# A change to a kernel

A Trainium2 kernel in raw Bass. Each change is traced through the code before it is run; then its result is given, and at the end why.

## The inputs

From the reference program:

~~~python
D_MODEL = 1024
BATCH = 1
SEQ = 256
DEPTH = 2
N_MIXERS = 2
GRID_W = 64
S5_WIDTH = D_MODEL // 2
S5_GROUP = 16
S5_STATE = 64
S5_GROUPS = S5_WIDTH // S5_GROUP
DT_MIN = 1e-3
DT_MAX = 1e-1
N_HEADS = 16
HEAD_DIM = D_MODEL // N_HEADS
WIN_ROWS_MAX = 8
WIN_COLS = 16
Q_COL_BLOCK = 16
COL_BAND = Q_COL_BLOCK + WIN_COLS
N_COL_BLOCKS = GRID_W // Q_COL_BLOCK
N_GROUPS = 4
EXPERTS_PER_GROUP = 8
TOP_K_IN_GROUP = 2
EXPERT_FF = D_MODEL // 4
PLE_DIM = 256
N_S5_LAYERS = (DEPTH + 1) // 2
N_NAT_LAYERS = DEPTH // 2
RMS_EPS = 1e-6
MASK_VALUE = -1e30
kernel_name = "hybrid_s5_natten_hmoe_encoder"
~~~

The reference program's inputs, by name, type and shape:

~~~text
x: float32 [1, 256, 1024]
p: float32 [2, 1, 256, 256]
norm_mix: float32 [2, 1024]
norm_ffn: float32 [2, 1024]
norm_ple: float32 [2, 1024]
s5_w_in: float32 [1, 1024, 512]
s5_lam_re: float32 [1, 2, 32, 64]
s5_lam_im: float32 [1, 2, 32, 64]
s5_log_dt: float32 [1, 2, 32]
s5_b_re: float32 [1, 2, 32, 64, 16]
s5_b_im: float32 [1, 2, 32, 64, 16]
s5_c_re: float32 [1, 2, 32, 16, 64]
s5_c_im: float32 [1, 2, 32, 16, 64]
s5_d: float32 [1, 512]
s5_w_out: float32 [1, 512, 2048]
nat_w_qkv: float32 [1, 1024, 3072]
nat_q_norm: float32 [1, 64]
nat_k_norm: float32 [1, 64]
nat_rpb: float32 [1, 16, 15, 31]
nat_w_o: float32 [1, 1024, 1024]
moe_w_group: float32 [2, 1024, 4]
moe_b_group: float32 [2, 4]
moe_w_expert: float32 [2, 1024, 32]
moe_b_expert: float32 [2, 32]
moe_w_gate: float32 [2, 4, 8, 1024, 256]
moe_w_up: float32 [2, 4, 8, 1024, 256]
moe_w_down: float32 [2, 4, 8, 256, 1024]
ple_w_proj: float32 [2, 256, 1024]
ple_w_gate: float32 [2, 1024, 1024]
~~~

## The kernel

This version passes the check below. Parts that the changes do not touch are left out, as marked.

~~~python
import math
from contextlib import ExitStack
import concourse.bass as bass
from concourse import mybir
F32 = mybir.dt.float32
F32R = mybir.dt.float32r
U32 = mybir.dt.uint32
I32 = mybir.dt.int32
ALU = mybir.AluOpType
ACT = mybir.ActivationFunctionType
AX = mybir.AxisListType
P = 128
D = 1024
T = 256
TT = T // P
KD = D // P
EPS = 1e-6
SG, SH, SP_ = 32, 16, 64
SW = SG * SH
L = 8
NC_ = T // L
NH, HD, GW, ROWS = 16, 64, 64, 4
WR, WC = 8, 16
QB, BAND = 16, 32
KB = BAND * ROWS
BAND_AT = (0, 8, 24, 32)
HPAIRS = NH // 2
MASKV = -1e30
NG, EG = 4, 8
NE = NG * EG
FF = 256
CAP = 64
# ... lines 33 to 35 left out
NP = NE // 2
# ... lines 37 to 40 left out
def bc(ap, axis, n):
    dims = [list(d) for d in ap.ap]
    dims.insert(axis, [0, n])
    return bass.AP(ap.tensor, ap.offset, dims)
def tokens(ap, t):
    (step, _), rest = list(ap.ap[0]), [list(d) for d in ap.ap[1:]]
    return bass.AP(ap.tensor, ap.offset + BAND * t * step, [[step, BAND], [GW * step, ROWS]] + rest)
def program(nc, I, out):
    ctx = ExitStack()
    with ctx:
        sems = {}
        def S(name):
            if name not in sems:
                sems[name] = ctx.enter_context(nc.semaphore(name))
            return sems[name]
        base = 16512
        addr = [base]
        def at(name, shape, dtype, off):
            return nc.alloc_sbuf_tensor_at(name, shape, dtype, offset=off)
# ... lines 60 to 67 left out
        ident = new("ident", [P, P])
# ... lines 69 to 89 left out
        A_H = A0 + 8192
        hhi = at("hhi", [P, TT, KD, P], F32R, A_H)
        hlo = at("hlo", [P, TT, KD, P], F32R, A_H + 8192)
        A_XG = A_H + 16384
        xg = at("xg", [P, KD, 2 * T], F32, A_XG)
        xw = at("xw", [P, 2, KD, 2 * CAP], F32, A_H + 8192)
        hT = at("hT", [P, KD, T], F32, A_XG)
        A_HI = A_XG + 32768
        A_O = A_HI + 32768
# ... lines 99 to 101 left out
        A_S = A_O + 8192
        rows = at("rows", [P, 10, P], F32, A_S)
# ... lines 104 to 110 left out
        A_W = A_S + 2048 + 4096
# ... lines 112 to 115 left out
        A_R = A_W + 5632
        RS = 6144
        assert A_R + 4 * RS * 4 <= 229368
        ring = [at(f"ring{s}", [P, RS], F32, A_R + s * RS * 4) for s in range(4)]
        ring += [at(f"ring{4 + s}", [P, RS], F32, A_XG + 16384 + s * RS * 4) for s in range(2)]
        S_OV = 3
        PS = ctx.enter_context(nc.psum_tensor("PS", [P, 8, 512], F32))
        HR, VARIANTS = NH * (2 * WR - 1), WC + 1 + 8 + 7
        bias_d = nc.dram_tensor("bias_d", (VARIANTS, HR, BAND), F32, kind="Internal").ap()
        rows_d = [nc.dram_tensor(f"rows_d{i}", (10, P), F32, kind="Internal").ap() for i in range(2)]
# ... lines 126 to 130 left out
        items = []
# ... lines 132 to 134 left out
        IT = {}
# ... lines 136 to 138 left out
        moe_item = []
# ... lines 140 to 162 left out
        IT["ple"].append(ple_items(1))
        prev, nth, last, cnt = [], [], {}, {}
        for n, (s, _) in enumerate(items):
            prev.append(last.get(s))
            last[s] = n
            cnt[s] = cnt.get(s, 0) + 1
            nth.append(cnt[s])
        chunks = [(n, c) for n in (IT["ple"][0][0], IT["ple"][0][2]) for c in range(4)]
        chunks += [(IT["qkv"][w], c) for w, c in ((0, 0), (0, 1), (1, 0), (1, 1), (0, 2), (0, 3), (1, 2), (1, 3))]
        chunks += [(IT["qkv"][w], c) for w in range(2, 6) for c in range(4)]
        chunks += [(n, c) for n in (IT["ple"][1][0], IT["ple"][1][2]) for c in range(4)]
        place = {nc_: m for m, nc_ in enumerate(chunks)}
        done = {IT["w_in"]: ("u_done", 1)}
        done.update({n: ("glu_done", 4) for n in IT["w_out"]})
        for i in range(2):
            done.update({moe_item[i] + e: ("gu_done", NP * i + e // 2 + 1) for e in range(NE)})
            done.update({n: ("split_done", place[n if (n, 3) in place else IT["ple"][i][0], 3] + 1)
                         for n in IT["ple"][i]})
# ... lines 181 to 188 stand in the diff
            for e in range(NE):
# ... lines 190 to 195 stand in the diff
            eng.wait_ge(down_loaded[items[n][0] // 2], 32 * nth_moe[n])
        XG_BANKS = (1, 2, 3, 5)
        V_BANK = (0, 5, 0, 2)
        block = ctx.enter_context(nc.Block())
        gains = [I["norm_mix"][0], I["norm_ffn"][0], I["norm_ple"][0],
                 I["norm_mix"][1], I["norm_ffn"][1], I["norm_ple"][1]]
# ... lines 202 to 206 left out
        gain_of.update({n: 6 for n in IT["ple"][1]})
        def pieces(n):
# ... lines 209 to 216 stand in the diff
        s5hT = at("s5hT", [P, KD, T], F32, A_H)
        uT = at("uT", [P, SW // P, L, NC_], F32, A_H)
        us = at("us", [P, SG, NC_], F32, A_H + 4096)
        vS = at("vS", [P, 8, 2, P], F32, A_O)
        braw = at("braw", [P, SP_, SH], F32, A_H + 8192)
# ... lines 222 to 228 stand in the diff
        mask = at("mask", [P, P], F32, A_S + 4096)
        lam = at("lam", [SG, 2, 2, SP_], F32, O1)
# ... lines 231 to 250 left out
        colsT = at("colsT", [10, P], F32, A_W + 2048)
# ... lines 252 to 279 left out
        den = at("den", [P, TT], F32, A_W + 3680)
# ... lines 281 to 289 stand in the diff
        qkw = at("qkw", [P, 2], F32, A_W + 1024)
        qT = at("qT", [P, NH // 2, T], F32, A_R + 16384)
# ... lines 292 to 299 stand in the diff
        rr = at("rr", [P, 4, 2 * TT], F32, A_W + 1184)
        hTh = at("hTh", [P, KD, T], F32R, A_XG)
# ... lines 302 to 312 left out
        oh_ov = at("oh_ov", [P, TT, CAP], F32, A_S)
# ... lines 314 to 321 left out
        def overflow_flag(eng, i):
            eng.wait_ge(S("many_ready"), i + 1)
            return eng.value_load(many[0:1, 0:1], min_val=0, max_val=2 * T)
        def overflow(eng, flag, body, first=None, last=None):
            with eng.If(flag > 0):
                if first:
                    first()
                with eng.Fori(0, NOV) as n:
                    body(n)
                if last:
                    last()
        SB = (0, 6)
        def load_router(eng, i):
            eng.dma_start(wr[:, :, 0:NG], blocks(I["moe_w_group"][i])).then_inc(S(f"router_loaded{i}"), 16)
            eng.dma_start(wr[:, :, 8:], blocks(I["moe_w_expert"][i])).then_inc(S(f"router_loaded{i}"), 16)
            eng.dma_start(rbias[:, 0:NG], bc(I["moe_b_group"][i], 0, P)).then_inc(S(f"router_loaded{i}"), 16)
            eng.dma_start(rbias[:, 8:], bc(I["moe_b_expert"][i], 0, P)).then_inc(S(f"router_loaded{i}"), 16)
        def seq(eng, sem):
# ... lines 340 to 344 left out
            def link(ins):
                eng.wait_ge(sem, mark(ins))
# ... lines 347 to 351 left out
        def _(sp):
            def load(n):
                s, parts = items[n]
                if prev[n] is not None:
                    name, value = done[prev[n]]
                    sp.wait_ge(S(name), value)
                for j, (c, src) in enumerate(parts):
                    w = math.prod(src.shape) // P
                    dst = ring[s][:, c:c + w]
# ... lines 361 to 382 stand in the diff
                    sp.wait_ge(S("d_done"), 2 * (NP * i + (e - 6) // 2) + 2)
                sp.dma_start(ring[s][:, 4096:6144], down_[1]).then_inc(down_loaded[s // 2], 16)
# ... lines 385 to 393 left out
            sp.dma_start(gain_s[:, :], bc(gains[0], 0, P)).then_inc(S("gain_s_loaded"), 16)
# ... lines 395 to 403 left out
            sp.dma_start(bias_d.rearrange("v a n -> (v a n)").rearrange("(p a n) -> p a n", p=P, a=4),
                         bc(blank[:, 0:blank_n], 1, 4)).then_inc(S("bias_blank"), 16)
            sp.wait_ge(S("uT_half"), 2)
            sp.wait_ge(S("uT_half"), 2)
            sp.dma_start(ud.rearrange("(k p) t -> p k t", p=P),
                         uT[:, :, :, :].rearrange("p k s c -> p k (s c)")).then_inc(S("ud_written"), 16)
            sp.wait_ge(S("ud_written"), 16)
            uv = ud.rearrange("(g h) (s c) -> s h g c", h=SH, s=L)
            for s in range(L):
# ... lines 413 to 418 stand in the diff
            load(IT["w_out"][1])
# ... lines 420 to 424 left out
            for v in range(15):
                c = v if v < 8 else v + 1
# ... lines 427 to 464 stand in the diff
                          I["moe_w_up"][i].rearrange("g j (p k) n -> p (g j) (k n)", k=KD),
                          I["moe_w_down"][i].rearrange("g j (p k) n -> p (g j) (k n)", k=2)]
                def more(n):
# ... lines 468 to 478 left out
                overflow(sp, overflow_flag(sp, i), more, lambda: sp.sem_inc(S(f"ov_free{i}"), 1),
# ... lines 480 to 483 left out
            for n in range(4):
                c, t = divmod(n, 2)
                cs = slice(512 * c, 512 * c + 512)
                sp.wait_ge(S("x_piece"), pieces(6) + n + 1)
# ... lines 488 to 490 left out
        def _(pool):
            link, _ = seq(pool, S("pool_own"))
# ... lines 493 to 498 left out
            pool.memset(blank[:, :], MASKV).then_inc(S("blank_ready"), 1)
# ... lines 500 to 521 left out
            def router_gain(i):
# ... lines 523 to 533 stand in the diff
            ct0, ct1 = sc[5][:, :, :], ctab[:, :, :]
            link(pool.tensor_scalar(t8, pq[:, 2], float(L), None, ALU.mult))
# ... lines 536 to 542 left out
            for n in range(8):
                q, c = divmod(n % 4, 2)
                g0 = slice(16 * q, 16 * q + 16)
                dst = (s5W if n < 4 else s5V)[:, c, g0]
# ... lines 547 to 561 left out
            pool.wait_ge(S("T1_ready"), SG // 4)
# ... lines 563 to 569 left out
                    .then_inc(S("vectors_loaded"), 16)
# ... lines 571 to 577 stand in the diff
            router_gain(1)
            norm_pow(3)
            pool.wait_ge(S("x_piece"), pieces(4))
# ... lines 581 to 587 left out
            def qk_pow(w):
                pool.wait_ge(S("qms_ready"), w + 1)
# ... lines 590 to 593 left out
            def bias_load(j):
# ... lines 595 to 599 left out
                for rq in range(ROWS):
                    for c0, c1, v0 in spans:
                        src = bass.AP(bias_d.tensor, (v0 * HR + WR - 1 - rq) * BAND,
                                      [[HR * BAND, c1 - c0], [(2 * WR - 1) * BAND, NH], [1, KB]])
                        pool.dma_start(bias_rows(t, s_, rq, c0, c1), src).then_inc(S("bias_loaded"), 16)
# ... lines 605 to 607 left out
            pool.wait_ge(S("qk_T"), 8)
            for n in range(2):
# ... lines 610 to 612 left out
                for j in (1, 2):
                    a = ROWS * BAND_AT[j]
# ... lines 615 to 621 stand in the diff
            link, _ = seq(ac, S("act_own"))
# ... lines 623 to 627 left out
            def piece_sq(n, m):
                c, t = divmod(m, 2)
                ac.wait_ge(S("x_piece"), pieces(n) + m + 1)
                ac.wait_ge(S("ss_ready"), TT + pieces(n) + m - 1)
                ac.activation(junk[:, m % 2, :], x[:, t, 512 * c:512 * c + 512], ACT.Square, accum_out=ss[:, n % 2, m:m + 1])\
                    .then_inc(S("ss_ready"), 1)
            def piece_evict(n, m):
                c, t = divmod(m, 2)
                ac.wait_ge(S("x_T"), pieces(n) + m + 1)
# ... lines 637 to 792 left out
            def moe(i):
# ... lines 794 to 804 left out
                for p in range(NP):
# ... lines 806 to 812 left out
                    if p == 2:
                        flag = overflow_flag(ac, i)
# ... lines 815 to 819 left out
                def more(n):
# ... lines 821 to 833 left out
            def ple(i):
# ... lines 835 to 868 left out
            def qkv_evict(w):
# ... lines 870 to 872 left out
                dst = qk[:, 0, 8 * w:8 * w + 8, :].rearrange("p a d -> p (a d)") if w < 4 else \
                    vt[:, 0, 512 * (w - 4):512 * (w - 4) + 512]
                ac.activation(dst, PS[:, 2 * (w % 2), :], ACT.Copy, scale=rstd[:, 1, 0:1]).then_inc(S("qkv_a"), 1)
            def square(w):
                ac.wait_ge(S("qkv_a"), w + 1)
                ac.wait_ge(S("qkv_d"), w + 1)
                if w >= 2:
                    ac.wait_ge(S("qms_ready"), w - 1)
                ac.activation(sq[:, w % 2], qk[:, :, 8 * w:8 * w + 8, :], ACT.Square).then_inc(S("sq_ready"), 1)
            def q_evict(w):
                for t in range(TT):
                    ac.wait_ge(S("qk_T"), 2 * w + t + 1)
# ... lines 885 to 902 left out
            ac.activation(warm[:, :], ones[:, 0:1], ACT.Exp)
# ... lines 904 to 910 stand in the diff
                if i >= 2:
                    ac.wait_ge(S("pv_done"), i - 1)
# ... lines 913 to 926 left out
        def _(ve):
# ... lines 928 to 1110 left out
            for n in range(4):
# ... lines 1112 to 1114 left out
                xs = x[:, t, 512 * c:512 * c + 512]
# ... lines 1116 to 1118 left out
            def route(i):
# ... lines 1120 to 1173 left out
                for r in range(1, T // CAP):
                    dst = pr1[:, :, :] if r == 1 else val[:, :, :]
# ... lines 1176 to 1196 left out
                ve.tensor_copy(colsT[:, :], PS[0:10, 7, 0:P]).then_inc(S("colsT_ready"), 1)
# ... lines 1198 to 1215 left out
            def gate(i, p):
                ve.wait_ge(S("silu_ready"), NP * i + p + 1)
                stt(act[:, p % 2], act[:, p % 2], wslot[:, p % 2, 0:1],
                    PS[:, 0, FF:2 * FF].rearrange("p (f k) -> p k f", k=2), ALU.mult, ALU.mult)\
                    .then_inc(S("act_ready"), 1)
# ... lines 1221 to 1226 left out
            def moe(i):
                stats(1 + 3 * i)
                link(ve.memset(mz[:, 0, :], 0.0))
                route(i)
                token_weights(i)
                cols_evict(i)
                ts(many[:, :], PS[0:1, 4, 0:1], 1.0, None, ALU.min).then_inc(S("many_ready"), 1)
                ve.wait_ge(S("rows_loaded"), 16 * (i + 1))
                slot_weights(i, 0)
                for p in range(NP):
                    if p:
                        actT_evict(i, p - 1)
                    gate(i, p)
# ... lines 1240 to 1243 left out
                    select(i, p)
                    if p == 2:
# ... lines 1246 to 1263 stand in the diff
                        for t in range(TT):
                            if j == 0:
                                ts(oh_ov[:, t, :], iota_slot[:, 0:CAP], slot[:, 0, t:t + 1], None, ALU.is_equal)\
                                    .then_inc(name("vector"), 1)
# ... lines 1268 to 1282 stand in the diff
                    ve.wait_ge(name("tensor"), n * 4 + 3)
                    ve.tensor_copy(actTo[:, :, :].rearrange("p k j -> p (k j)"), PS[:, 3, 0:2 * CAP])\
                        .then_inc(name("vector"), 1)
# ... lines 1286 to 1299 stand in the diff
                ve.wait_ge(S("sg_ready"), 4 * i + n + 1)
                link(tt(sg[b][:, :], sg[b][:, :], PS[:, n, :], ALU.mult))
                xs = x[:, t, 512 * c:512 * c + 512]
                tt(xs, xs, sg[b][:, :], ALU.add).then_inc(S("x_piece"), 1)
            def ple(i):
                ga, _, gb = IT["ple"][i]
# ... lines 1306 to 1337 left out
            def qkv_evict(w):
# ... lines 1339 to 1341 left out
                dst = qk[:, 1, 8 * w:8 * w + 8, :].rearrange("p a d -> p (a d)") if w < 4 else \
# ... lines 1343 to 1376 left out
            def scores(i):
# ... lines 1378 to 1380 left out
                ve.wait_ge(S("s_done"), i + 1)
# ... lines 1382 to 1397 stand in the diff
            for i in range(HPAIRS + 3):
                if i < HPAIRS:
# ... lines 1400 to 1406 left out
            def wo_add(n):
                c, t = divmod(n, 2)
                ve.wait_ge(S("wo_done"), n + 1)
                xs = x[:, t, 512 * c:512 * c + 512]
                tt(xs, xs, PS[:, 4 + n, :], ALU.add).then_inc(S("x_piece"), 1)
# ... lines 1412 to 1421 left out
        def _(pe):
            mm = pe.matmul
# ... lines 1424 to 1432 left out
            def piece_T(n, m):
# ... lines 1434 to 1441 left out
                for j in range(4):
                    o_ = 512 * c + P * j
# ... lines 1444 to 1499 left out
            def weights_T(n):
# ... lines 1501 to 1503 left out
                for gg in range(2):
                    for c in range(2):
                        o_ = 256 * gg + 128 * c
# ... lines 1507 to 1509 left out
            def inputs(m):
# ... lines 1511 to 1522 left out
                ins.then_inc(S("v_done"), 1)
            def inputs_T(m):
                pe.wait_ge(S("vS_ready"), m + 1)
                pe.wait_ge(S("cT_ready"), 2)
                for b in (2 * m, 2 * m + 1):
                    for c in range(2):
                        ins = pe.transpose(PS[:, 4 + 2 * c + b // 4, P * (b % 4):P * (b % 4) + P], vS[:, b, c],
                                           ident[:, :])
                ins.then_inc(S("v_T"), 1)
            for n in range(8):
                weights_T(n)
            pe.wait_ge(S("us_loaded"), 16 * L)
            inputs(0)
            inputs(1)
            for n in range(8, 12):
                weights_T(n)
# ... lines 1539 to 1546 left out
            def outputs(b, lhs, rhs, first, last):
                for j in range(4):
                    g = 4 * b + j
                    ins = mm(PS[NC_ * j:NC_ * j + NC_, 6 + b // 4, P * (b % 4):P * (b % 4) + P], lhs(j, b), rhs(g),
# ... lines 1551 to 1561 stand in the diff
            pe.wait_ge(S("prod_ready"), 8)
            for n in range(SG // 4):
                pe.wait_ge(S("sum_ready"), 6 + 2 * (n // (SG // 8)))
# ... lines 1565 to 1567 left out
                for gg in range(4):
                    for c in range(2):
                        for d in range(2):
# ... lines 1571 to 1574 left out
                            if (gg, c) == (3, 1):
                                ins.then_inc(S("T_done"), 1)
# ... lines 1577 to 1583 stand in the diff
                    outputs(b, lambda j, b_: sc[n][:, 4 * b_ + j, :],
                            lambda g: s5V[:, w // 2, g].rearrange("p l h -> p (l h)"), False, w == 3)
# ... lines 1586 to 1595 left out
            for n in range(4):
                c, t = divmod(n, 2)
                if n >= 2:
                    pe.wait_ge(S("x_piece"), n - 1)
                for k in range(4):
# ... lines 1601 to 1607 left out
                    for w in range(2):
                        wv = ring[w][:, 0:4 * D].rearrange("p (k n) -> p k n", k=4)
                        ins = mm(PS[:, 4 + 2 * (n % 2) + w, :], yT[4][:, k, P * t:P * t + P],
                                 wv[:, k, 512 * c:512 * c + 512], start=k == 0, stop=k == 3)
                ins.then_inc(S("glu_done"), 1)
            router_last(0)
            def gather(i, k):
# ... lines 1615 to 1623 left out
                ins.then_inc(S("xg_written"), 1)
            def cols_T(i):
# ... lines 1626 to 1656 stand in the diff
                for k in range(2):
                    ins = pe.transpose(PS[:, 1, P * k:P * k + P], act[:, p % 2, k, :], ident[:, :])
                ins.then_inc(S("act_T"), 1)
            def down(i, p, n):
                wd = []
                for h_ in range(2):
                    it = moe_item[i] + 2 * p + h_
                    if n == 0 and h_ == 0:
                        down_arrived(pe, it)
                    wd.append(ring[items[it][0]][:, 4096:6144].rearrange("p (k n) -> p k n", k=2))
                if n == 0:
                    pe.wait_ge(S("actT_ready"), NP * i + p + 1)
                    if NP * i + p:
# ... lines 1670 to 1675 left out
            def combine(i, p):
                pe.wait_ge(S("selT_ready"), NP * i + p + 1)
                for n in range(2):
# ... lines 1679 to 1684 left out
                    if (p, n) == (NP - 1, 0):
                        ins.then_inc(S("comb_first"), 1)
                ins.then_inc(S("comb_done"), 1)
            def p_transposes(i):
# ... lines 1689 to 1691 left out
                pe.wait_ge(S("act_ready"), NP * (i + 1))
# ... lines 1693 to 1702 left out
            def moe(i):
# ... lines 1704 to 1710 left out
                mm(PS[:, 0, TT * NE:(TT + 1) * NE], ones[:, :], cm[:, :], start=True, stop=True).then_inc(S("pos_done"), 1)
# ... lines 1712 to 1714 left out
                for k in range(KD):
# ... lines 1716 to 1726 stand in the diff
                    if p:
                        down(i, p - 1, 0)
                        down(i, p - 1, 1)
                    if p == 2:
                        flag = overflow_flag(pe, i)
# ... lines 1732 to 1738 left out
                proj(i, 1)
# ... lines 1740 to 1749 stand in the diff
                    for t in range(TT):
                        mm(PS[0:CAP, 1, T:T + 1], oh_ov[:, t, :], wtok[:, t, bass.ds(n % NE, 1)],
                           start=t == 0, stop=t == 1)
                    for t in range(TT):
                        ins = mm(PS[0:CAP, 1, T + 1:T + 2], oh_ov[:, t, :], wtok[:, t, NE:NE + 1],
                                 start=t == 0, stop=t == 1)
# ... lines 1756 to 1785 stand in the diff
                    proj(i, 1)
                overflow(pe, flag, more, last=proj_again)
            def ple(i):
                ga, _, gb = IT["ple"][i]
# ... lines 1790 to 1820 left out
            def qk_T(w):
# ... lines 1822 to 1830 left out
            def scores(i):
# ... lines 1832 to 1841 left out
                for j in range(4):
                    t, s_ = divmod(j, 2)
                    k0 = ROWS * BAND_AT[j]
# ... lines 1845 to 1848 left out
                ins.then_inc(S("s_done"), 1)
            def prob_T(i):
                pe.wait_ge(S("prob_ready"), i + 1)
                if i:
                    pe.wait_ge(S("probT_ready"), i)
                else:
# ... lines 1855 to 1861 stand in the diff
                pe.wait_ge(S(f"v_bands{i // (HPAIRS // 2)}"), 64)
# ... lines 1863 to 1869 left out
                ins.then_inc(S("pv_done"), 1)
# ... lines 1871 to 1882 left out
            def wo_mm(c, t, k):
                wv = ring[items[IT["wo"][c]][0]][:, 0:4096].rearrange("p (k n) -> p k n", k=KD)
# ... lines 1885 to 1933 left out
~~~

## The check

Each version is built for the chip and then run in the instruction-level simulator with its race detector on. The run must end, and the outputs must be finite and agree with the reference within bounds. A version can fail by a data race, a semaphore race, a deadlock, NaN or inf, wrong values, a read of memory that it has not written, or a refusal by the build. The simulator fills memory that was never written with NaN and refuses most reads of bytes that still belong to an earlier tile. The race detector takes semaphore waits and drains, with what follows from them, as order. Queue order serves between TensorE's matmuls and transposes, except in the row-tile case below; on another engine it does not order a compute instruction's write after an earlier compute instruction's read, whatever the distance. It also counts as data races, when nothing orders them, two engines on one PSUM bank and 32-partition quadrant, reads included; two matmuls from different row tiles of one tiling mode into one bank and quadrant; and two Pool instructions in which different Q7 cores both read or both write the same 16 partitions, the cores being counted from each operand's start partition. A wait on an engine's compute instruction covers its earlier compute instructions. Most reads of SBUF or PSUM bytes last written under another tensor's name are refused, padding included.

## Change 1, to the kernel above

~~~diff
--- before.py
+++ after.py
@@ -181,8 +181,6 @@
         done.update({n: ("split_done", place[n, 3] + 1) for n in IT["qkv"]})
         done.update({n: ("wo_done", 2 * c + 2) for c, n in enumerate(IT["wo"])})
         loaded = [S(f"slot_loaded{s}") for s in range(6)]
-        PARTS = ((0, 2), (2, 4), (4, KD))
-        part_loaded = [[S(f"part_loaded{n}_{m}") for m in range(2)] for n in range(2)]
         down_loaded = [S(f"down_loaded{s}") for s in range(3)]
         nth_moe, cnt_ = {}, {}
         for i in range(2):
@@ -190,6 +188,8 @@
                 s_ = items[moe_item[i] + e][0]
                 cnt_[s_] = cnt_.get(s_, 0) + 1
                 nth_moe[moe_item[i] + e] = cnt_[s_]
+        gate6 = at("gate6", [P, KD * FF], F32, A_O)
+        EARLY = 6
         def arrived(eng, n):
             eng.wait_ge(loaded[items[n][0]], 48 * nth[n])
         def down_arrived(eng, n):
@@ -209,8 +209,8 @@
             return 4 * (n - 1)
         O1 = A_R + RS * 4
         A_T = A_R + 2 * RS * 4
-        s5W = at("s5W", [P, 2, SG, L, SH], F32, A_XG)
-        s5V = at("s5V", [P, 2, SG, L, SH], F32, A_HI)
+        s5W = at("s5W", [P, 2, SG, L, SH], F32, A_HI)
+        s5V = at("s5V", [P, 2, SG, L, SH], F32, A_XG)
         s5WT = at("s5WT", [P, SG, 2, P], F32, A_T)
         tmp = [at(f"tmp{n}", [P, SG // 2, L, SH], F32, A_T + 32768 + 8192 * n) for n in range(2)]
         s5T = [at("s5T0", [P, SG, P], F32, A_T + 32768), at("s5T1", [P, SG, P], F32, A_T)]
@@ -222,7 +222,7 @@
         bbar = at("bbar", [P, 2, SG, SH], F32, A_H + 12288)
         stab = at("stab", [P, SG, NC_], F32, A_H + 8192)
         ctab = at("ctab", [P, SG, NC_], F32, A_W)
-        blank = at("blank", [P, 512], F32, A_HI + 32768 - 2048)
+        blank = at("blank", [P, 512], F32, A_XG + 32768 - 2048)
         dec = at("dec", [P, SG, NC_], F32, O1 + 16384)
         craw = at("craw", [P, 2, 4, 2, SP_], F32, A_R + 16384)
         cT = at("cT", [P, 2, SG, SH], F32, A_R + 16384 + 4096)
@@ -281,9 +281,9 @@
         pr1 = at("pr1", [P, 2, TT], F32, A_W + 3712)
         past = at("past", [P, 1], F32, A_W + 3744)
         qk = at("qk", [P, TT, 2 * NH, HD], F32, A_HI)
-        vt = at("vt", [P, TT, D], F32, A_HI + 16384)
+        vt = at("vt", [P, TT, D], F32, A_HI + 24576)
         vb = at("vb", [P, 2, D], F32, A_HI)
-        sq = at("sq", [P, 2, TT, 8, HD], F32, A_HI + 24576)
+        sq = at("sq", [P, 2, TT, 8, HD], F32, A_HI + 16384)
         qss = at("qss", [P, TT, 2 * NH], F32, A_W)
         qms = at("qms", [P, TT, 2 * NH], F32, A_W + 256)
         qrs = at("qrs", [P, TT, 2 * NH], F32, A_W + 512)
@@ -292,8 +292,8 @@
         kT = at("kT", [P, NH // 2, T], F32, A_R + RS * 4 + 16384)
         oT = at("oT", [P, NH // 2, T], F32, A_O)
         bias = at("bias", [P, NH, TT, ROWS, BAND], F32, A_H)
-        prob = at("prob", [P, 4, 2 * TT, KB], F32, A_HI + 24576)
-        probT = at("probT", [P, 2, 2 * TT, P], F32, A_HI + 8192)
+        prob = [at(f"prob{n}", [P, 2 * TT, KB], F32, A_XG + 6144 + 2048 * n if n else A_S) for n in range(4)]
+        probT = at("probT", [P, 2, 2 * TT, P], F32, A_XG)
         qkw8 = at("qkw8", [P, 1], F32, A_W + 1248)
         mx = at("mx", [P, 4, 2 * TT], F32, A_W + 1056)
         rs = at("rs", [P, 4, 2 * TT], F32, A_W + 1120)
@@ -361,22 +361,16 @@
                     if len(src.shape) == 3 and src.shape[0] == P:
                         dst = dst.rearrange("p (k n) -> p k n", k=src.shape[1])
                     sp.dma_start(dst, src).then_inc(loaded[s], 48 - 16 * (len(parts) - 1) if j == 0 else 16)
-            def load_gate_up(n):
-                s, (gate_, up_, _) = items[n]
-                if prev[n] is not None:
-                    name, value = done[prev[n]]
-                    sp.wait_ge(S(name), value)
-                sp.dma_start(ring[s][:, 0:2048], gate_[1]).then_inc(loaded[s], 32)
-                sp.dma_start(ring[s][:, 2048:4096], up_[1]).then_inc(loaded[s], 16)
-            def load_part(n, m, first_part):
-                s, (gate_, up_, _) = items[n]
-                a, b = [FF * k for k in PARTS[m]]
-                for w, src in enumerate((gate_[1], up_[1])):
-                    dst = ring[s][:, 2048 * w + a:2048 * w + b]
-                    if m == 0:
-                        sp.dma_start(dst, src[:, a:b]).then_inc(loaded[s], 32 - 16 * w)
-                    else:
-                        sp.dma_start(dst, src[:, a:b]).then_inc(part_loaded[first_part][m - 1], 16)
+            def load_gate(i, e):
+                n = moe_item[i] + e
+                s, (gate_, _, _) = items[n]
+                sp.dma_start(ring[s][:, 0:2048], gate_[1])\
+                    .then_inc(loaded[s & ~1], 48 if e == EARLY + 1 else 16 if e % 2 else 32)
+            def load_early_gate(i):
+                sp.dma_start(gate6[:, :], items[moe_item[i] + EARLY][1][0][1]).then_inc(S("gate6_loaded"), 16)
+            def load_up(i, e):
+                s, (_, up_, _) = items[moe_item[i] + e]
+                sp.dma_start(ring[s][:, 2048:4096], up_[1]).then_inc(loaded[s | 1], 16 if e % 2 else 32)
             def load_down(i, e):
                 s, (_, _, down_) = items[moe_item[i] + e]
                 if e >= 6:
@@ -413,6 +407,9 @@
                 sp.dma_start(us[SH * s:SH * s + SH, :, :], uv[s]).then_inc(S("us_loaded"), 16)
             load_router(sp, 0)
             load(IT["w_out"][0])
+            sp.wait_ge(S("v_done"), 4)
+            load_down(0, 0)
+            load_gate(0, 1)
             sp.wait_ge(S("dec_ready"), 2)
             sp.wait_ge(S("ctab_ready"), 1)
             sp.wait_ge(S("prod_ready"), 2)
@@ -427,38 +424,69 @@
                 k0 = 0 if v < 8 else WC
                 sp.dma_start(bias_d[WC + 1 + v, :, k0:k0 + WC], bass.AP(rpb, WC - 1 - c, [[R, HR], [1, WC]]))\
                     .then_inc(S("windows_set"), 16)
+            sp.wait_ge(S("T_done"), SG // 2)
+            load_gate(0, 3)
+            load_up(0, 3)
+            load_down(0, 2)
+            load_down(0, 3)
+            sp.wait_ge(S("T_used"), 1)
+            load_gate(0, 0)
+            load_up(0, 0)
+            load_up(0, 1)
+            load_down(0, 1)
             sp.wait_ge(S("y_done"), 2)
+            load_gate(0, 2)
+            load_up(0, 2)
+            load_down(0, 4)
+            load_down(0, 5)
+            sp.wait_ge(S("glu_done"), 4)
+            for e in (4, 5):
+                load_gate(0, e)
+                load_up(0, e)
+            sp.wait_ge(S("x_piece"), 4)
+            load_early_gate(0)
             for i in range(2):
-                m0 = moe_item[i]
-                for p in range(NP + 1):
-                    if (i, p) == (1, 1):
-                        sp.wait_ge(S("pv_done"), HPAIRS)
-                    if p in (3, 4):
-                        for m in range(3):
-                            if m < 2:
-                                sp.wait_ge(S("gu_part"), 4 * i + 2 * (p - 3) + m + 1)
-                            else:
-                                sp.wait_ge(S("gu_done"), NP * i + p - 2)
-                            load_part(m0 + 2 * p, m, p - 3)
-                            load_part(m0 + 2 * p + 1, m, p - 3)
-                    elif p < NP:
-                        load_gate_up(m0 + 2 * p)
-                        load_gate_up(m0 + 2 * p + 1)
-                    if p == 2:
-                        load_down(i, 2 * p)
-                        load_down(i, 2 * p + 1)
-                        sp.wait_ge(S("colsT_ready"), i + 1)
-                        sp.dma_start(rows_d[i], colsT[:, :]).then_inc(S("rows_written"), 16)
-                        sp.wait_ge(S("xg_written"), KD * (i + 1))
-                        sp.wait_ge(S("rows_written"), 16 * (i + 1))
-                        sp.dma_start(rows[:, :, :].rearrange("p a n -> p (a n)"),
-                                     bc(rows_d[i].rearrange("a n -> (a n)"), 0, P)).then_inc(S("rows_loaded"), 16)
-                    elif p < 3:
-                        load_down(i, 2 * p)
-                        load_down(i, 2 * p + 1)
-                    elif p > 3:
-                        if p == NP:
-                            load(IT["ple"][i][1])
+                if i:
+                    for w, e in ((4, 0), (5, 1)):
+                        sp.wait_ge(S("split_done"), place[IT["qkv"][w], 3] + 1)
+                        load_gate(i, e)
+                        load_up(i, e)
+                        load_down(i, e)
+                    load_gate(i, 2)
+                    load_up(i, 2)
+                    sp.wait_ge(S("qms_ready"), 4)
+                    sp.wait_ge(S("qk_T"), 8)
+                    load_gate(i, 3)
+                    load_up(i, 3)
+                    sp.wait_ge(S("s_done"), HPAIRS)
+                    load_down(i, 4)
+                    load_down(i, 5)
+                    sp.wait_ge(S("pv_done"), HPAIRS)
+                    load_down(i, 2)
+                    load_down(i, 3)
+                    for e in (4, 5):
+                        sp.wait_ge(S("wo_done"), 2 * (e - 4) + 2)
+                        load_gate(i, e)
+                        load_up(i, e)
+                    load_early_gate(i)
+                sp.wait_ge(S("colsT_ready"), i + 1)
+                sp.dma_start(rows_d[i], colsT[:, :]).then_inc(S("rows_written"), 16)
+                sp.wait_ge(S("xg_written"), KD * (i + 1))
+                sp.wait_ge(S("rows_written"), 16 * (i + 1))
+                sp.dma_start(rows[:, :, :].rearrange("p a n -> p (a n)"),
+                             bc(rows_d[i].rearrange("a n -> (a n)"), 0, P)).then_inc(S("rows_loaded"), 16)
+                for p in range(3, NP + 1):
+                    if p < NP:
+                        sp.wait_ge(S("gate_done"), NP * i + p - 2)
+                        for e in (2 * p, 2 * p + 1):
+                            if e != EARLY:
+                                load_gate(i, e)
+                        sp.wait_ge(S("gu_done"), NP * i + p - 2)
+                        load_up(i, 2 * p)
+                        load_up(i, 2 * p + 1)
+                    else:
+                        load(IT["ple"][i][1])
+                    if p > 3:
                         load_down(i, 2 * p - 2)
                         load_down(i, 2 * p - 1)
                 wviews = [I["moe_w_gate"][i].rearrange("g j (p k) n -> p (g j) (k n)", k=KD),
@@ -523,11 +551,6 @@
                 pool.wait_ge(S(f"router_loaded{i}"), 64)
                 pool.tensor_tensor(wr[:, :, :], wr[:, :, :], bc(gcol[:, BLOCK_GAIN[1 + 3 * i], :], 2, NL), ALU.mult)\
                     .then_inc(S("wr_ready"), 1)
-            def keep(i):
-                pool.wait_ge(S("x_piece"), pieces(2 + 3 * i))
-                pool.wait_ge(S("xg_written"), KD * (i + 1))
-                for t in range(TT):
-                    pool.tensor_copy(h[:, t, :], x[:, t, :]).then_inc(S("h_kept"), 1)
             norm_pow(0)
             pool.wait_ge(S("phase_ready"), 1)
             t8, t8n = t32[:, 0], t32[:, 1]
@@ -571,7 +594,6 @@
             pool.wait_ge(S("vectors_loaded"), 16 * 7)
             router_gain(0)
             norm_pow(1)
-            keep(0)
             norm_pow(2)
             link(pool.memset(wr[:, :, NG:8], 0.0))
             load_router(pool, 1)
@@ -615,7 +637,6 @@
                     pool.dma_start(vb[0:P - a % P, j - 1, cs], vt[a % P:P, 0, cs]).then_inc(S(f"v_bands{n}"), 16)
                     pool.dma_start(vb[P - a % P:P, j - 1, cs], vt[0:a % P, 1, cs]).then_inc(S(f"v_bands{n}"), 16)
             norm_pow(4)
-            keep(1)
             norm_pow(5)
         @block.scalar
         def _(ac):
@@ -904,7 +925,7 @@
             def softmax_exp(i):
                 ac.wait_ge(S("mx_ready"), i + 1)
                 for c in range(2 * TT):
-                    ac.activation(prob[:, i % 4, c, :], prob[:, i % 4, c, :], ACT.Exp, bias=mx[:, i % 4, c:c + 1],
+                    ac.activation(prob[i % 4][:, c, :], prob[i % 4][:, c, :], ACT.Exp, bias=mx[:, i % 4, c:c + 1],
                                   accum_out=rs[:, i % 4, c:c + 1]).then_inc(S("exp_ready"), 1)
             def probT_evict(i):
                 ac.wait_ge(S("prob_T"), i + 1)
@@ -1246,18 +1267,7 @@
                         flag = overflow_flag(ve, i)
                 actT_evict(i, NP - 1)
                 out_lo(i, NP - 1)
-                ve.wait_ge(S("h_kept"), TT * (i + 1))
                 link(ts(slot, slot, -float(NE * CAP), None, ALU.add))
-                for c in range(2):
-                    if c == 0:
-                        ve.wait_ge(S("comb_first"), i + 1)
-                    else:
-                        ve.wait_ge(S("comb_done"), NP * (i + 1))
-                    for t in range(TT):
-                        xs = x[:, t, 512 * c:512 * c + 512]
-                        ins = tt(xs, xs, PS[:, 4 + 2 * t + c, :], ALU.add)
-                ins.then_inc(S("x_summed"), 1)
-                ve.wait_ge(S("x_summed"), i + 1)
                 def more(n):
                     name = lambda what: S(f"ov_{what}{i}")
                     for j in range(2):
@@ -1268,15 +1278,15 @@
                             else:
                                 stt(oh_ov[:, t, :], iota_slot[:, 0:CAP], slot[:, 1, t:t + 1], oh_ov[:, t, :],
                                     ALU.is_equal, ALU.add).then_inc(name("vector"), 1)
-                        ve.wait_ge(name("vector"), n * 10 + 2 * j + 2)
+                        ve.wait_ge(name("vector"), n * 9 + 2 * j + 2)
                     ts(slot, slot, -float(CAP), None, ALU.add).then_inc(name("vector"), 1)
-                    ve.wait_ge(name("vector"), n * 10 + 5)
+                    ve.wait_ge(name("vector"), n * 9 + 5)
                     ve.wait_ge(name("tensor"), n * 4 + 1)
                     tt(xo[:, :, :], PS[:, 0, :].rearrange("p (k j) -> p k j", k=KD),
                        bc(gcol[:, ROW_GAIN[1 + 3 * i], :], 2, CAP), ALU.mult)
                     ve.tensor_copy(selTo[:, :], PS[0:CAP, 1, 0:T])
                     ve.tensor_copy(wso[:, :], PS[0:CAP, 1, T:T + 2]).then_inc(name("vector"), 1)
-                    ve.wait_ge(name("vector"), n * 10 + 6)
+                    ve.wait_ge(name("vector"), n * 9 + 6)
                     ve.wait_ge(name("silu"), n + 1)
                     stt(acto[:, :], slu[:, :], wso[:, 0:1], PS[0:CAP, 2, FF:2 * FF], ALU.mult, ALU.mult)\
                         .then_inc(name("vector"), 1)
@@ -1286,14 +1296,15 @@
                     ve.wait_ge(name("free"), n + 2)
                     ve.tensor_copy(oo[:, :].rearrange("p (b n) -> p b n", b=2), PS[0:CAP, 0:2, :]).then_inc(name("vector"), 1)
                     ve.wait_ge(name("tensor"), n * 4 + 4)
+                overflow(ve, flag, more, lambda: ve.wait_ge(S("comb_done"), NP * (i + 1)))
+                for c in range(2):
+                    if c == 0:
+                        ve.wait_ge(S("comb_first"), i + 1)
+                    else:
+                        ve.wait_ge(S("comb_done"), NP * (i + 1))
                     for t in range(TT):
-                        for c in range(2):
-                            xs = x[:, t, 512 * c:512 * c + 512]
-                            ins = tt(xs, xs, PS[:, 4 + 2 * t + c, :], ALU.add)
-                    ins.then_inc(name("vector"), 1)
-                    ve.wait_ge(name("vector"), n * 10 + 10)
-                overflow(ve, flag, more)
-                ve.sem_inc(S("x_piece"), 4)
+                        xs = x[:, t, 512 * c:512 * c + 512]
+                        tt(xs, xs, PS[:, 4 + 2 * t + c, :], ALU.add).then_inc(S("x_piece"), 1)
             def ple_evict(i, n):
                 c, t = divmod(n, 2)
                 b = n % 2
@@ -1382,16 +1393,16 @@
                 if i >= 4:
                     ve.wait_ge(S("prob_T"), i - 3)
                 b0 = SB[i % 2]
-                tt(prob[:, b].rearrange("p (h t) (c r) -> p h t c r", h=2, c=BAND),
+                tt(prob[b][:, :, :].rearrange("p (h t) (c r) -> p h t c r", h=2, c=BAND),
                    PS[:, b0:b0 + 2, 0:256].rearrange("p h (t c r) -> p h t c r", t=TT, c=BAND),
                    bias[:, 2 * i:2 * i + 2].rearrange("p h t r c -> p h t c r"), ALU.add).then_inc(S("sb_ready"), 1)
                 ve.wait_ge(S("sb_ready"), i + 1)
-                ve.tensor_reduce(mx[:, b, :], prob[:, b], AX.X, ALU.max, negate=True).then_inc(S("mx_ready"), 1)
+                ve.tensor_reduce(mx[:, b, :], prob[b][:, :, :], AX.X, ALU.max, negate=True).then_inc(S("mx_ready"), 1)
             def normalise(i):
                 b = i % 4
                 ve.wait_ge(S("exp_ready"), 2 * TT * (i + 1))
                 link(ve.reciprocal(rr[:, b, :], rs[:, b, :]))
-                tt(prob[:, b], prob[:, b], bc(rr[:, b, :], 2, KB), ALU.mult).then_inc(S("prob_ready"), 1)
+                tt(prob[b][:, :, :], prob[b][:, :, :], bc(rr[:, b, :], 2, KB), ALU.mult).then_inc(S("prob_ready"), 1)
             def out_evict(i):
                 ve.wait_ge(S("pv_done"), i + 1)
                 ve.tensor_copy(oT[:, i, :], PS[:, 3, 0:T]).then_inc(S("oT_ready"), 1)
@@ -1551,11 +1562,14 @@
                              start=first, stop=last and b % 4 == 3)
                 if last and b % 4 == 3:
                     ins.then_inc(S("y_done"), 1)
-            def outputs_now(b):
+                return ins
+            def outputs_now(b, last=False):
                 pe.wait_ge(S("T0_ready"), max(b + 1, 2))
                 pe.wait_ge(S("T1_ready"), b + 1)
                 for d in range(2):
-                    outputs(b, lambda j, b_: us[:, 8 * j + b_, :], lambda g: s5T[d][:, g, :], (b % 4, d) == (0, 0), False)
+                    ins = outputs(b, lambda j, b_: us[:, 8 * j + b_, :], lambda g: s5T[d][:, g, :], (b % 4, d) == (0, 0), False)
+                if last:
+                    ins.then_inc(S("T_used"), 1)
             pe.wait_ge(S("WT_ready"), 16)
             pe.wait_ge(S("consts"), 1)
             keep_busy(4)
@@ -1577,7 +1591,7 @@
                 if n >= 2:
                     outputs_now(n - 2)
             outputs_now(6)
-            outputs_now(7)
+            outputs_now(7, True)
             for w, n in enumerate((0, 4, 1, 5)):
                 pe.wait_ge(S("S_ready"), w + 1)
                 for b in range(8):
@@ -1626,31 +1640,29 @@
                 pe.wait_ge(S("cols_ready"), i + 1)
                 mm(PS[0:1, 4, 0:1], past[:, :], ones[:, 0:1], start=True, stop=True)
                 pe.transpose(PS[0:10, 7, 0:P], cols[:, :], ident[:, :]).then_inc(S("cols_T"), 1)
-            def gate_up(i, p, k0, k1):
+            def gate_up(i, p, u):
                 n = NP * i + p
-                q, o_ = divmod(p, 2)
-                wv = []
-                for h_ in range(2):
-                    it = moe_item[i] + 2 * p + h_
-                    if k0 == 0:
-                        arrived(pe, it)
-                    wv.append(ring[items[it][0]][:, 0:4096].rearrange("p (u k f) -> p k u f", u=2, k=KD))
-                if p == 0 and k0 == 0:
-                    pe.wait_ge(S("xw_half"), 2 * i + 2)
-                else:
-                    pe.wait_ge(S("xw_ready"), 2 * n + 2)
-                if k0 == 0 and n:
-                    pe.wait_ge(S("act_ready"), n)
-                for k in range(k0, k1):
-                    if k in (2, 4) and p in (3, 4):
-                        pe.wait_ge(part_loaded[p - 3][k // 2 - 1], 64 * (i + 1))
+                its = [moe_item[i] + 2 * p + h_ for h_ in range(2)]
+                wv = [ring[items[it][0]][:, 2048 * u:2048 * u + 2048] for it in its]
+                arrived(pe, its[u])
+                if u == 0:
+                    if 2 * p == EARLY:
+                        wv[0] = gate6[:, :]
+                        pe.wait_ge(S("gate6_loaded"), 16 * (i + 1))
+                    if p == 0:
+                        pe.wait_ge(S("xw_half"), 2 * i + 2)
+                    else:
+                        pe.wait_ge(S("xw_ready"), 2 * n + 2)
+                    if n:
+                        pe.wait_ge(S("act_ready"), n)
+                for k in range(KD):
+                    if p == 0 and u == 0 and k == 4:
+                        pe.wait_ge(S("xw_ready"), 2 * n + 2)
                     for h_ in range(2):
-                        ins = mm(PS[CAP * h_:CAP * h_ + CAP, 0, :].rearrange("p (u f) -> p u f", u=2),
-                                 xw[:, p % 2, k, CAP * h_:CAP * h_ + CAP], wv[h_][:, k], start=k == 0, stop=k == KD - 1)
-                    if k in (1, 3) and p < 2:
-                        ins.then_inc(S("gu_part"), 1)
-                if k1 == KD:
-                    ins.then_inc(S("gu_done"), 1)
+                        ins = mm(PS[CAP * h_:CAP * h_ + CAP, 0, FF * u:FF * u + FF],
+                                 xw[:, p % 2, k, CAP * h_:CAP * h_ + CAP], wv[h_][:, FF * k:FF * k + FF],
+                                 start=k == 0, stop=k == KD - 1)
+                ins.then_inc(S("gu_done") if u else S("gate_done"), 1)
             def act_transposes(i, p):
                 pe.wait_ge(S("act_ready"), NP * i + p + 1)
                 pe.wait_ge(S("actT_ready"), NP * i + p)
@@ -1716,11 +1728,12 @@
                     gather(i, k)
                     if k == 5:
                         cols_T(i)
-                gate_up(i, 0, 0, 4)
-                gate_up(i, 0, 4, KD)
+                gate_up(i, 0, 0)
+                gate_up(i, 0, 1)
                 for p in range(NP):
                     if p:
-                        gate_up(i, p, 0, KD)
+                        gate_up(i, p, 0)
+                        gate_up(i, p, 1)
                         act_transposes(i, p - 1)
                     if p >= 2:
                         combine(i, p - 2)
@@ -1740,10 +1753,10 @@
                 combine(i, NP - 1)
                 def more(n):
                     name = lambda what: S(f"ov_{what}{i}")
-                    pe.wait_ge(name("vector"), n * 10 + 5)
+                    pe.wait_ge(name("vector"), n * 9 + 5)
                     for k in range(KD):
                         for t in range(TT):
-                            mm(PS[:, 0, CAP * k:CAP * k + CAP], h[:, t, k::KD], oh_ov[:, t, :],
+                            mm(PS[:, 0, CAP * k:CAP * k + CAP], x[:, t, k::KD], oh_ov[:, t, :],
                                start=t == 0, stop=t == 1)
                     for t in range(TT):
                         mm(PS[0:CAP, 1, P * t:P * t + P], oh_ov[:, t, :], ident[:, :], start=True, stop=True)
@@ -1756,30 +1769,30 @@
                     ins.then_inc(name("tensor"), 1)
                     s = S_OV
                     pe.wait_ge(S(f"ov_loaded{i}"), n * 48 + 48)
-                    pe.wait_ge(name("vector"), n * 10 + 6)
+                    pe.wait_ge(name("vector"), n * 9 + 6)
                     wv = ring[s][:, 0:4096].rearrange("p (u k f) -> p u k f", u=2, k=KD)
                     for u in range(2):
                         for k in range(KD):
                             ins = mm(PS[0:CAP, 2, FF * u:FF * u + FF], xo[:, k, :], wv[:, u, k, :],
                                      start=k == 0, stop=k == KD - 1)
                     ins.then_inc(name("tensor"), 1)
-                    pe.wait_ge(name("vector"), n * 10 + 7)
+                    pe.wait_ge(name("vector"), n * 9 + 7)
                     for k in range(2):
                         ins = mm(PS[:, 3, CAP * k:CAP * k + CAP], acto[:, k::2], ident[0:CAP, 0:CAP],
                                  start=True, stop=True)
                     ins.then_inc(name("tensor"), 1)
-                    pe.wait_ge(name("vector"), n * 10 + 8)
+                    pe.wait_ge(name("vector"), n * 9 + 8)
                     wd = ring[s][:, 4096:6144].rearrange("p (k n) -> p k n", k=2)
                     for c in range(2):
                         for k in range(2):
                             ins = mm(PS[0:CAP, c, :], actTo[:, k, :], wd[:, k, 512 * c:512 * c + 512],
                                      start=k == 0, stop=k == 1)
                     ins.then_inc(name("free"), 1)
-                    pe.wait_ge(name("vector"), n * 10 + 9)
+                    pe.wait_ge(name("vector"), n * 9 + 9)
                     for t in range(TT):
                         for c in range(2):
                             ins = mm(PS[:, 4 + 2 * t + c, :], selTo[:, P * t:P * t + P], oo[:, 512 * c:512 * c + 512],
-                                     start=True, stop=True)
+                                     start=False, stop=True)
                     ins.then_inc(name("tensor"), 1)
                 def proj_again():
                     proj(i, 0)
@@ -1855,7 +1868,7 @@
                     pe.wait_ge(S("qkv_a"), 6)
                     pe.wait_ge(S("qkv_d"), 6)
                 for c in range(2 * TT):
-                    ins = pe.transpose(PS[:, 2, P * c:P * c + P], prob[:, i % 4, c, :], ident[:, :])
+                    ins = pe.transpose(PS[:, 2, P * c:P * c + P], prob[i % 4][:, c, :], ident[:, :])
                 ins.then_inc(S("prob_T"), 1)
             def values(i):
                 pe.wait_ge(S("probT_ready"), i + 1)
~~~

### Trace

1. Hunks in order.
- `PARTS`/`part_loaded` go; `gate6` (8192 B at A_O) and `EARLY = 6` come.
- `s5W`, `s5V` swap A_XG and A_HI; `blank` follows s5V's tail; `vt`, `sq` swap.
- `prob` becomes four tensors (A_S, A_XG+8192/10240/12288); `probT` goes to A_XG.
- SP: `load_gate` counts on `loaded[s & ~1]`, `load_up` on `loaded[s | 1]`; loads are reissued earlier behind hand-written waits.
- Pool: `keep` goes. VE: the sum into x moves after the overflow; `vector` counts 9 per trip.
- PE: `T_used`; `gate_up` is split by u, with `gate_done`; overflow reads x and adds into banks 4-7 with `start=False`.

2. Which slots do the experts use? `load_gate(0, 4)` and `(0, 5)` wait `glu_done` 4, and w_out sits in `ring[0]`, `ring[1]`, so e=4,5 fit slots 0,1. With six slots that gives e=0→2, 1→3, 2→4, 3→5, 6→2, 7→3. Memory agrees: slot 2 starts at A_T, slot 3 at A_T+24576, slot 4 at A_XG+16384, slot 5 at A_HI+8192. The item table is left out; every new wait matches this map.

3. S5 loads. After `v_done` 4, down(0,0) writes A_T+16384..24576 and gate(0,1) A_T+24576..32768, both in `s5WT`, already consumed. After `T_done` 16, slot 5 and slot 4's down (A_HI..+8192) cover only the new `s5W`. After `T_used`, slot 2's gate and up cover `s5T1` (A_T, 16384 B), and slot 3's up and down cover `s5T0` (A_T+32768, 16384 B). `ins.then_inc(S("T_used"), 1)` is on the last matmul using them. After `y_done` 2, slot 4's gate and up cover s5V's upper half. These close. The homes of `sc` and other small tables are left out.

4. Attention buffers. qk is A_HI..+16384, sq +16384..+24576, vt +24576..+32768. gate and up of e=3 write +8192..+24576 after `qms_ready` 4 and `qk_T` 8, the last reads of sq and qk. down(1,3) lands on vt after `pv_done`. down(1,2) lands on vb, likewise. probT's 4096 B over hTh is first written after `prob_T`, whose first trip waits `qkv_a` 6 and `qkv_d` 6. The A_S tenants are partly unprinted.

5. PSUM in `gate_up`: u=0 and u=1 share bank 0, columns 0-255 and 256-511. The `start` at u=1, k=0 clears the has_written bits of the whole bank. The Trainium skill's PSUM page says that clears bits, not data, and gate is complete by then, so no sum is lost. h_ = 0 and 1 use different quadrants. `act_ready` n guards the reuse.

6. Overflow. `start=False` adds onto combine's groups in banks 4-7, whose bits are set. VE reads those banks only after `tensor` n*4+4, or after `comb_first`/`comb_done`. VE increments per trip: 4 + 1 + 1 + 1 + 1 + 1 = 9, matching n*9 and the waits 5 through 9. x stays unwritten until after `overflow(...)`, so PE's x reads are clean. The four `x_piece` increments replace `sem_inc(..., 4)` in order m = 2c+t. `h_kept`'s only printed wait went with it.

7. Counts on `loaded`. A pair gives `loaded[even]` 32+16 from gates and `loaded[odd]` 32+16 from ups. For e=6,7 the gate of 7 alone gives 48. Totals match `48 * nth`. In the steady loop, pair p's gates follow `gate_done` NP*i+p-2, hence follow PE's wait on the previous pair. Ups follow `gu_done`. No mixing there.

8. At layer 1, is a pair counter ever raised before the slot's previous user has waited on it? SP runs `for w, e in ((4, 0), (5, 1))`: wait for qkv[4]'s last split, then `load_gate(1, 0)`, `load_up(1, 0)`. The first increments `loaded[2]`, whose earlier load qkv[4] is consumed. The second does `.then_inc(loaded[s | 1], 16 if e % 2 else 32)` with s=2, so it adds 32 to `loaded[3]`.

9. Slot 3 then belongs to qkv[5]: the next trip waits qkv[5]'s split before writing slot 3 for e=1. `load` gives that item 48 on the same `loaded[3]`, and `arrived` waits `48 * nth` there. `chunks` places all four qkv[4] chunks before qkv[5]'s, so `split_done` at place[qkv[4], 3]+1 does not imply that the splitter has passed `arrived` for qkv[5]. SP itself never waits on `loaded[3]`. The bytes do not collide, since up(1,0) writes slot 2, but the counter does.

10. Numbers: let B be the count before qkv[5]'s load. The splitter needs B+48. up(1,0) may give 32, and 16 of qkv[5]'s 48 may complete the sum with qkv[5] still partly in flight. Does one SP queue order them? The DMA page of the Trainium skill says completion is not FIFO per issuing engine, and that two DMAs in flight on one semaphore can satisfy a wait early. The old `load_gate_up` counted only on its own slot's semaphore behind `done[prev[n]]`, so it lacked this mixing. The splitter's own lines are left out; an unseen earlier wait on slot 3 could close it, but no printed one does.

11. The same shape recurs: `wo_done` 2 releases e=4, and `load_up(1, 4)` adds 32 to `loaded[1]`. `done` frees wo[1], the slot-1 user, only at `wo_done` 4. Whether PE waits for both wo items up front is not printed.

12. gate6 at A_O: the layer-1 load follows `wo_done` 4, when oT is consumed. The layer-0 load follows `x_piece` 4, after vS. Other A_O tenants are not printed.

13. Weighing. Addresses, bank flags and overflow counts close on the printed lines. The open fault is the pair counter `loaded[3]`, raised by up(1,0) while qkv[5]'s wait on it may be pending, with `loaded[1]` as a possible second. It concerns ordering, so it needs no unlucky schedule to be reported. The forecast is a semaphore race, tempered by the unprinted splitter.

Verdict before the run: it fails with a semaphore race (chance of passing: 36 in 100).

### Result

The version failed with a semaphore race.

~~~text
SemaphoreRace: SP (I-492) increments semaphore 103:slot_loaded3 from 384 to 416 and is not ordered after Activation (I-1867)'s wait for it >= 384, which can be met by SP (I-485) (incremented it to 384) and also by SP (I-485) (incremented it to 384) and this update: on hardware the wait may pass after either.
~~~

## Trying a fix

Steps 8 to 10 found it: SP I-492 is up(1,0), raising `slot_loaded3` from 384 to 416 beside Activation I-1867's wait for qkv[5]'s 384. The repair tried here puts that increment behind qkv[5]'s split. Step 11's `loaded[1]` gets the same behind wo[1].

~~~diff
--- before.py
+++ after.py
@@ -451,5 +451,7 @@
                         sp.wait_ge(S("split_done"), place[IT["qkv"][w], 3] + 1)
                         load_gate(i, e)
-                        load_up(i, e)
+                        if e == 1:
+                            load_up(i, 0)
+                            load_up(i, 1)
                         load_down(i, e)
                     load_gate(i, 2)
@@ -468,5 +470,7 @@
                         sp.wait_ge(S("wo_done"), 2 * (e - 4) + 2)
                         load_gate(i, e)
-                        load_up(i, e)
+                        if e == 5:
+                            load_up(i, 4)
+                            load_up(i, 5)
                     load_early_gate(i)
                 sp.wait_ge(S("colsT_ready"), i + 1)
~~~

Both ups of the first pair now follow the `split_done` wait for qkv[5], so `slot_loaded3` rises only after Activation's wait for 384. The ups of e=4 and e=5 likewise follow `wo_done` 4. Totals stay 48 per pair and counter, and no waited event depends on the delayed loads. The risk is a second fault behind the first, in an unprinted tenant of A_S, A_O or A_XG, or in another wait on a slot counter. Chance of passing: 66 in 100.

The patched version passed the check.

The run confirms that the patch cures the reported race; it was not run on a chip. It gives up an overlap: up(1,0) now waits for qkv[5]'s split and up(1,4) for `wo_done` 4, though their own bytes were free earlier. A separate semaphore for the up halves, with the matching waits on PE, might avoid that. The `wo_done` hunk was not tested alone. Naming the two instructions' items leaned on the left-out item table and splitter lines.

## Why change 1 failed

For a wait for at least a count that DMA increments still in flight have to meet, an increment that the wait did not count is safe only if it is ordered after the wait or after the increments that the wait counted. The printed lines gave the extra 32 neither. The message reports the missing order after Activation's wait for 384. The Trainium skill's DMA page adds that two DMAs in flight on one semaphore can pass a wait before the earlier has landed, so a chip could split partly stale qkv weights (not run). In the earlier kernel `load_gate_up` used its own `loaded[s]` after `done[prev[n]]`.

The trace in hindsight. The forecast was right. Step 8 decided it by following `s | 1` from slot 2 to slot 3; steps 9 and 10 supplied the pending wait and the missing order. The message settles the doubt in step 10: no left-out wait orders the increment. The value 384 = 48·8 fits six layer-0 experts in slot 3 (288) plus two other items, an inference since the item table is left out. Step 11's second candidate, `loaded[1]` after `wo_done` 2, rested on unprinted lines and is unconfirmed: the patched version orders it too, and no run tested it alone. The slot map of step 2 was inferred, and the printed waits agree with it.

To carry over. When a change moves DMA completions onto a semaphore shared by paired slots, check each increment against every earlier wait on that semaphore that does not count it, including those of the neighbouring slot's previous user: it must be ordered after that wait or after the increments which that wait counts. A wait that frees the written bytes need not give that order.
